# Reworking the a/b (decay and beta) projection into column-tiled matmuls plus a selection matmul, with the surrounding TensorE, ScalarE and VectorE schedule reordered

A Trainium2 kernel in raw Bass, reviewed for correctness before it was run.

## The reference

~~~python
import jax, jax.numpy as jnp
from jax import lax
import numpy as np
D_MODEL = 1024
BATCH = 1
SEQ = 256
DEPTH = 1
DEC_BATCH = 8
DEC_SEQ = 4
PAST_LEN = 2048
PAGE_SIZE = 128
N_META = 16
D_CONV = D_MODEL
CONV_W = 31
DN_HEADS = 8
DN_DK = 128
DN_DV = 128
DN_QK = DN_HEADS * DN_DK
DN_V = DN_HEADS * DN_DV
DN_QKV = 2 * DN_QK + DN_V
SHORT_W = 4
CHUNK = 64
O_GLU = 0
O_Q = O_GLU + 2 * D_CONV
O_K = O_Q + DN_QK
O_V = O_K + DN_QK
O_Z = O_V + DN_V
O_A = O_Z + DN_V
O_B = O_A + DN_HEADS
O_GATE = O_B + DN_HEADS
IN_COLS = O_GATE + 2 * D_MODEL
N_EXPERTS = 32
TOP_K = 4
D_FF = D_MODEL
SWIGLU_LIMIT = 7.0
SWIGLU_ALPHA = 1.702
MOE_BLOCK = 128
EPS = 1e-6
kernel_name = 'hybrid_conformer_gdn_moe_step'
def rmsnorm(x, w):
    xf = x.astype(jnp.float32)
    y = xf * lax.rsqrt(jnp.mean(xf * xf, axis=-1, keepdims=True) + EPS)
    return (y * w.astype(jnp.float32)).astype(x.dtype)
def layernorm(x, g, b):
    xf = x.astype(jnp.float32)
    mu = jnp.mean(xf, axis=-1, keepdims=True)
    var = jnp.mean(jnp.square(xf - mu), axis=-1, keepdims=True)
    y = (xf - mu) * lax.rsqrt(var + EPS) * g.astype(jnp.float32) + b.astype(jnp.float32)
    return y.astype(x.dtype)
def l2norm(x):
    xf = x.astype(jnp.float32)
    return xf * lax.rsqrt(jnp.sum(xf * xf, axis=-1, keepdims=True) + EPS)
def causal_dwconv(x_hist, w):
    C = x_hist.shape[-1]
    return lax.conv_general_dilated(
        x_hist, w.astype(x_hist.dtype)[:, None, :], window_strides=(1,), padding='VALID',
        dimension_numbers=('NWC', 'WIO', 'NWC'), feature_group_count=C)
def gated_delta_chunked(q, k, v, g, beta, S0):
    N, L, H, DK = q.shape
    DV = v.shape[-1]
    nc = L // CHUNK
    f32 = jnp.float32
    def to_chunks(t):
        t = t.astype(f32).reshape((N, nc, CHUNK, H) + t.shape[3:])
        return jnp.moveaxis(t, 3, 1)
    q, k, v, g, beta = [to_chunks(t) for t in (q, k, v, g, beta)]
    gc = jnp.cumsum(g, axis=-1)
    causal = jnp.tril(jnp.ones((CHUNK, CHUNK), dtype=bool))
    strict = jnp.tril(jnp.ones((CHUNK, CHUNK), dtype=bool), k=-1)
    diff = gc[..., :, None] - gc[..., None, :]
    decay = jnp.where(causal, jnp.exp(jnp.where(causal, diff, 0.0)), 0.0)
    kb = k * beta[..., None]
    m_low = jnp.where(strict, jnp.einsum('nhcid,nhcjd->nhcij', kb, k) * decay, 0.0)
    a_mat = m_low + jnp.eye(CHUNK, dtype=f32)
    rhs = jnp.concatenate([v * beta[..., None], kb * jnp.exp(gc)[..., None]], axis=-1)
    sol = lax.linalg.triangular_solve(a_mat, rhs, left_side=True, lower=True)
    u = sol[..., :DV]
    w = sol[..., DV:]
    qk = jnp.where(causal, jnp.einsum('nhcid,nhcjd->nhcij', q, k) * decay, 0.0)
    q_dec = q * jnp.exp(gc)[..., None]
    g_last = gc[..., -1]
    k_dec = k * jnp.exp(g_last[..., None] - gc)[..., None]
    def step(S, xs):
        u_c, w_c, qk_c, qd_c, kd_c, gl_c = xs
        v_new = u_c - jnp.einsum('nhid,nhde->nhie', w_c, S)
        o = jnp.einsum('nhid,nhde->nhie', qd_c, S) + jnp.einsum('nhij,nhje->nhie', qk_c, v_new)
        S = S * jnp.exp(gl_c)[..., None, None] + jnp.einsum('nhid,nhie->nhde', kd_c, v_new)
        return S, o
    xs = tuple(jnp.moveaxis(t, 2, 0) for t in (u, w, qk, q_dec, k_dec, g_last))
    S, o = lax.scan(step, S0, xs)
    o = jnp.transpose(o, (1, 0, 3, 2, 4)).reshape(N, L, H, DV)
    return o, S
def moe(xn, w_router, b_router, w_up, b_up, w_down, b_down):
    N, L, D = xn.shape
    T = N * L
    f32 = jnp.float32
    xf = xn.reshape(T, D)
    logits = (xf @ w_router + b_router).astype(f32)
    top_v, top_i = lax.top_k(logits, TOP_K)
    gates = jax.nn.softmax(top_v, axis=-1)
    A = T * TOP_K
    n_blocks = -(-A // MOE_BLOCK) + N_EXPERTS
    R = n_blocks * MOE_BLOCK
    flat_e = top_i.reshape(-1).astype(jnp.int32)
    order = jnp.argsort(flat_e)
    se = flat_e[order]
    stok = (order // TOP_K).astype(jnp.int32)
    sgate = gates.reshape(-1)[order]
    counts = jnp.bincount(flat_e, length=N_EXPERTS)
    padded = (counts + MOE_BLOCK - 1) // MOE_BLOCK * MOE_BLOCK
    pend = jnp.cumsum(padded)
    pstart = pend - padded
    start = jnp.cumsum(counts) - counts
    dest = pstart[se] + jnp.arange(A) - start[se]
    tok_pad = jnp.full((R,), T, dtype=jnp.int32).at[dest].set(stok)
    gate_pad = jnp.zeros((R,), f32).at[dest].set(sgate)
    block_e = jnp.minimum(jnp.searchsorted(pend, jnp.arange(n_blocks) * MOE_BLOCK, side='right'),
                          N_EXPERTS - 1)
    x_ext = jnp.concatenate([xf, jnp.zeros((1, D), xf.dtype)], axis=0)
    xb = x_ext[tok_pad].reshape(n_blocks, MOE_BLOCK, D)
    def expert_block(args):
        xblk, e = args
        hmid = xblk @ w_up[e] + b_up[e]
        hg = jnp.minimum(hmid[:, :D_FF], SWIGLU_LIMIT)
        hl = jnp.clip(hmid[:, D_FF:], -SWIGLU_LIMIT, SWIGLU_LIMIT)
        act = hg * jax.nn.sigmoid(SWIGLU_ALPHA * hg) * (hl + 1.0)
        return act @ w_down[e] + b_down[e]
    yb = lax.map(expert_block, (xb, block_e))
    contrib = yb.reshape(R, D).astype(f32) * gate_pad[:, None]
    y = jax.ops.segment_sum(contrib, tok_pad, num_segments=T + 1)[:T]
    return y.astype(xn.dtype).reshape(N, L, D)
def _layer(h, conf_hist, dn_hist, S0, front_pad, lp):
    (norm_mix, w_in, w_conf_dw, b_conf_dw, ln_conf_g, ln_conf_b, w_conf_out, b_conf_out,
     w_dn_conv, dn_a_log, dn_dt_bias, dn_norm_w, w_dn_out, w_out,
     norm_ffn, w_router, b_router, w_up, b_up, w_down, b_down) = lp
    N, L, _ = h.shape
    f32 = jnp.float32
    xn = rmsnorm(h, norm_mix)
    p = xn @ w_in
    u = p[..., O_GLU:O_GLU + D_CONV] * jax.nn.sigmoid(p[..., O_GLU + D_CONV:O_Q])
    u_hist = jnp.concatenate([conf_hist.astype(u.dtype), u], axis=1)
    c = causal_dwconv(u_hist, w_conf_dw) + b_conf_dw
    c = jax.nn.silu(layernorm(c, ln_conf_g, ln_conf_b))
    y_a = c @ w_conf_out + b_conf_out
    qkv_hist = jnp.concatenate([dn_hist.astype(p.dtype), p[..., O_Q:O_Z]], axis=1)
    qkv = jax.nn.silu(causal_dwconv(qkv_hist, w_dn_conv))
    q = l2norm(qkv[..., :DN_QK].reshape(N, L, DN_HEADS, DN_DK)) * (DN_DK ** -0.5)
    k = l2norm(qkv[..., DN_QK:2 * DN_QK].reshape(N, L, DN_HEADS, DN_DK))
    v = qkv[..., 2 * DN_QK:].reshape(N, L, DN_HEADS, DN_DV).astype(f32)
    beta = jax.nn.sigmoid(p[..., O_B:O_GATE].astype(f32))
    g = -jnp.exp(dn_a_log.astype(f32)) * jax.nn.softplus(p[..., O_A:O_B].astype(f32) + dn_dt_bias.astype(f32))
    back = (-(front_pad + L)) % CHUNK
    def pad(t):
        return jnp.pad(t, [(0, 0), (front_pad, back)] + [(0, 0)] * (t.ndim - 2))
    o, S = gated_delta_chunked(pad(q), pad(k), pad(v), pad(g), pad(beta), S0.astype(f32))
    o = o[:, front_pad:front_pad + L]
    o = o * lax.rsqrt(jnp.mean(o * o, axis=-1, keepdims=True) + EPS) * dn_norm_w.astype(f32)
    o = o * jax.nn.silu(p[..., O_Z:O_A].reshape(N, L, DN_HEADS, DN_DV).astype(f32))
    y_b = o.reshape(N, L, DN_V).astype(h.dtype) @ w_dn_out
    gate = jax.nn.sigmoid(p[..., O_GATE:])
    mixed = gate[..., :D_MODEL] * y_a + gate[..., D_MODEL:] * y_b
    h = h + mixed @ w_out
    h = h + moe(rmsnorm(h, norm_ffn), w_router, b_router, w_up, b_up, w_down, b_down)
    return h, u_hist[:, -(CONV_W - 1):], qkv_hist[:, -(SHORT_W - 1):], S
def setup_inputs(seed: int = 0) -> dict:
    key = jax.random.key(seed)
    ks = jax.random.split(key, 32)
    f32 = jnp.float32
    nrm = lambda k, shape, s: jax.random.normal(k, shape, f32) * s
    dt = jnp.exp(jax.random.uniform(ks[12], (DEPTH, DN_HEADS), f32, np.log(1e-3), np.log(1e-1)))
    return {
        'x_prompt': nrm(ks[0], (BATCH, SEQ, D_MODEL), 1.0),
        'x_sample': nrm(ks[1], (DEC_BATCH, DEC_SEQ, D_MODEL), 1.0),
        'state_conf_conv': nrm(ks[2], (DEPTH, DEC_BATCH, CONV_W - 1, D_CONV), 0.5),
        'state_dn_conv': nrm(ks[3], (DEPTH, DEC_BATCH, SHORT_W - 1, DN_QKV), 1.0),
        'state_dn_S': nrm(ks[4], (DEPTH, DEC_BATCH, DN_HEADS, DN_DK, DN_DV), 0.5),
        'meta_tokens': nrm(ks[5], (N_META, D_MODEL), 1.0),
        'norm_mix': 1.0 + nrm(ks[6], (DEPTH, D_MODEL), 0.02),
        'w_in': nrm(ks[7], (DEPTH, D_MODEL, IN_COLS), D_MODEL ** -0.5),
        'w_conf_dw': nrm(ks[8], (DEPTH, CONV_W, D_CONV), CONV_W ** -0.5),
        'b_conf_dw': nrm(ks[9], (DEPTH, D_CONV), 0.02),
        'ln_conf_g': 1.0 + nrm(ks[10], (DEPTH, D_CONV), 0.02),
        'ln_conf_b': nrm(ks[11], (DEPTH, D_CONV), 0.02),
        'w_conf_out': nrm(ks[13], (DEPTH, D_CONV, D_MODEL), D_CONV ** -0.5),
        'b_conf_out': nrm(ks[14], (DEPTH, D_MODEL), 0.02),
        'w_dn_conv': nrm(ks[15], (DEPTH, SHORT_W, DN_QKV), SHORT_W ** -0.5),
        'dn_a_log': jnp.log(jax.random.uniform(ks[16], (DEPTH, DN_HEADS), f32, 1.0, 16.0)),
        'dn_dt_bias': dt + jnp.log(-jnp.expm1(-dt)),
        'dn_norm_w': 1.0 + nrm(ks[17], (DEPTH, DN_DV), 0.02),
        'w_dn_out': nrm(ks[18], (DEPTH, DN_V, D_MODEL), DN_V ** -0.5),
        'w_out': nrm(ks[19], (DEPTH, D_MODEL, D_MODEL), D_MODEL ** -0.5),
        'norm_ffn': 1.0 + nrm(ks[20], (DEPTH, D_MODEL), 0.02),
        'w_router': nrm(ks[21], (DEPTH, D_MODEL, N_EXPERTS), D_MODEL ** -0.5),
        'b_router': nrm(ks[22], (DEPTH, N_EXPERTS), 0.01),
        'w_up': nrm(ks[23], (DEPTH, N_EXPERTS, D_MODEL, 2 * D_FF), D_MODEL ** -0.5),
        'b_up': nrm(ks[24], (DEPTH, N_EXPERTS, 2 * D_FF), 0.02),
        'w_down': nrm(ks[25], (DEPTH, N_EXPERTS, D_FF, D_MODEL), D_FF ** -0.5),
        'b_down': nrm(ks[26], (DEPTH, N_EXPERTS, D_MODEL), 0.02),
        'norm_final': 1.0 + nrm(ks[27], (D_MODEL,), 0.02),
    }
def reference(x_prompt, x_sample, state_conf_conv, state_dn_conv, state_dn_S, meta_tokens,
              norm_mix, w_in, w_conf_dw, b_conf_dw, ln_conf_g, ln_conf_b, w_conf_out, b_conf_out,
              w_dn_conv, dn_a_log, dn_dt_bias, dn_norm_w, w_dn_out, w_out,
              norm_ffn, w_router, b_router, w_up, b_up, w_down, b_down, norm_final):
    B = x_prompt.shape[0]
    meta = jnp.broadcast_to(meta_tokens[None].astype(x_prompt.dtype), (B, N_META, D_MODEL))
    hp = jnp.concatenate([meta, x_prompt], axis=1)
    hs = x_sample
    prompt_front = (-N_META) % CHUNK
    sample_front = (PAST_LEN - N_META) % CHUNK
    cp, dp, sp, cs, ds, ss = [], [], [], [], [], []
    for l in range(DEPTH):
        lp = (norm_mix[l], w_in[l], w_conf_dw[l], b_conf_dw[l], ln_conf_g[l], ln_conf_b[l],
              w_conf_out[l], b_conf_out[l], w_dn_conv[l], dn_a_log[l], dn_dt_bias[l], dn_norm_w[l],
              w_dn_out[l], w_out[l], norm_ffn[l], w_router[l], b_router[l], w_up[l], b_up[l],
              w_down[l], b_down[l])
        hp, c1, c2, c3 = _layer(
            hp, jnp.zeros((B, CONV_W - 1, D_CONV), hp.dtype), jnp.zeros((B, SHORT_W - 1, DN_QKV), hp.dtype),
            jnp.zeros((B, DN_HEADS, DN_DK, DN_DV), jnp.float32), prompt_front, lp)
        hs, d1, d2, d3 = _layer(hs, state_conf_conv[l], state_dn_conv[l], state_dn_S[l], sample_front, lp)
        cp.append(c1); dp.append(c2); sp.append(c3)
        cs.append(d1); ds.append(d2); ss.append(d3)
    y_prompt = rmsnorm(hp, norm_final)[:, N_META:]
    y_sample = rmsnorm(hs, norm_final)
    return (y_prompt, y_sample, jnp.stack(cp), jnp.stack(dp), jnp.stack(sp),
            jnp.stack(cs), jnp.stack(ds), jnp.stack(ss))
_drawn_inputs = setup_inputs
def setup_inputs(seed=0):
    import zlib
    import numpy as np
    out = dict(_drawn_inputs(seed))
    spreads = {}
    factors = {'b_up': 5.39, 'b_down': 6.266, 'norm_final': 3.094}
    for name, (base, spread) in spreads.items():
        noise = np.random.default_rng([zlib.crc32(name.encode()), seed]).standard_normal(out[name].shape)
        drawn = base * np.exp(spread * noise) if base else spread * noise
        out[name] = __import__('jax').numpy.asarray(drawn.astype(out[name].dtype))
    for name, factor in factors.items():
        out[name] = (out[name] * factor).astype(out[name].dtype)
    return out
~~~

## The kernel before

This version passed the check below.

Parts that the change does not touch are left out, as marked.

~~~python
import concourse.bass as bass
from concourse import mybir
from contextlib import ExitStack
import math
F32 = mybir.dt.float32
I32 = mybir.dt.int32
U32 = mybir.dt.uint32
ALU = mybir.AluOpType
ACT = mybir.ActivationFunctionType
AX = mybir.AxisListType
P = 128
D = 1024
KC = D // P
META = 16
SEQ = 256
NB, NS = 8, 4
PT = META + SEQ
T = PT + NB * NS
H = 8
CW = 31
CH = CW - 1
SW = 4
SH = SW - 1
UW = CH + PT + NB * (CH + NS)
QW = SH + PT + NB * (SH + NS)
NE = 32
TOPK = 4
SL = 32
G = P // SL
W = D // G
XB = ((T - META) * TOPK - NE) // SL
NT = NE + XB
NMORE = -(-(T - META) // SL) - 1
LAST = 6
FIXED = NE - LAST
N_INFO = 1 + NT + NE
HALF = 512
V_ROUND = 2
EPS = 1e-6
O_Z = 5120
O_A = 6144
O_GATE = 6160
BIG = 1e30
LEVELS = 7
R_DW, R_NMIX, R_BDW, R_LNG, R_LNB, R_BCO, R_DN = 0, 31, 32, 33, 34, 35, 36
R_NF = R_DN + 3 * SW
NROWS = R_NF + 1
WRING = 4
A_UH = WRING * 2048
A_SQ = A_UH
A_XNT = A_UH + KC * UW
A_PRE = A_XNT + KC * T
A_XN = A_PRE + 8 * QW
A_PROW = A_XN + 3 * D
A_CH = A_PROW + D
A_KN = A_PRE + 8 * QW
A_QO = A_KN + KC * T
A_DH = A_QO + 3072
A_S0 = 0
A_UNIT = 8192
A_PROJ = 16384
A_PACK = A_PROJ
ARENA = 24576
def steps(names):
    return {name: i + 1 for i, name in enumerate(names.split())}
PE_STEP = steps("spread sums rows u qk ktr vtr umtr zt1 v1 zt2 v2 zt3 v3 ks vnm sm qs vns os ot")
DVE_STEP = steps("gb sums dt_arg dt uu qk kd x0 x1 x2 x3 vmm s r o scaled out")
ACT_STEP = steps("packed exps dt vb zt1 zt2 zt3 oq vns root")
POOL_STEP = steps("const um kmask qmask0 um0 qmask um1 um2 um3 vm0 vm1")
def first(b):
    return isinstance(b, int) and b == 0
XROWS = [128, 128, 48]
HROWS = [128, 128, T - PT]
TS = slice(META, T)
# ... lines 75 to 80 left out
def build(nc, a):
    ctx = ExitStack()
    with ctx:
        def sb(name, shape, dt=F32):
            return ctx.enter_context(nc.sbuf_tensor(name, shape, dt))
        def sem(name):
            return ctx.enter_context(nc.semaphore(name))
# ... lines 88 to 163 left out
        S = u_s.rearrange("p (h n) -> p h n", h=H)
# ... lines 165 to 186 left out
        head_m, head_s, pair_m = const(8), const(4), const(2)
        seq_s = const(NB)
        tmask = const(NB * 32).rearrange("p (n t) -> p n t", n=NB)
        gb_tmp = const(32)
        gb_p = const(6).rearrange("p (a n) -> p a n", a=2)
        sums_p, ex_p, nbe_p = const(9), const(6), const(3)
        dec_s = const(NB * H)
        egc, nbe = const(8), const(8)
        o_ss, o_rstd = small(18), small(18)
        square = heads(aflat[:, 1024:2048], P)
        def o_tok(c):
            return qkv[:, 16:24, h_cols(c)]
        proj = arena[:, A_PROJ:A_PROJ + 8192].rearrange("p (k n) -> p k n", k=KC)
        wout = arena[:, A_UNIT:A_UNIT + 8192].rearrange("p (k n) -> p k n", k=KC)
        sq = arena[:, A_SQ:A_SQ + KC * T].rearrange("p (k n) -> p k n", k=KC)
        part_sums = [temps[:, T * i:T * (i + 1)] for i in range(2)]
        mu = temps[:, 1024:1024 + T]
        rsc = temps[:, 1024 + T:1024 + 2 * T]
        sqh = [temps[:, T * i:T * (i + 1)] for i in range(3)]
        norms = [arena[:, o:o + KC * T].rearrange("p (k n) -> p k n", k=KC) for o in (A_UH, A_KN)]
        nfin = aflat[:, 0:1024]
        nfin_q = aflat[:, 1024:1024 + W]
        qflat = qkv[:, :, :].rearrange("p k n -> p (k n)")
        xn2 = qflat[:, 0:3072].rearrange("p (c n) -> p c n", c=3)
        xn2T = zs
        lg = temps[:, 0:96].rearrange("p (c n) -> p c n", c=3)
        oh = temps[:, 128:512].rearrange("p (c r n) -> p c r n", c=3, r=TOPK)
        ohm = temps[:, 512:896].rearrange("p (c r n) -> p c r n", c=3, r=TOPK)
        gmat = temps[:, 2688:2688 + 3 * G * NE].rearrange("p (c q n) -> p c q n", c=3, q=G)
        rt = [temps[:, 1024 + 96 * i:1120 + 96 * i].rearrange("p (c n) -> p c n", c=3) for i in range(9)]
        cnt, nbx, xs = (temps[:, 2048 + 32 * i:2080 + 32 * i] for i in range(3))
        mask4 = temps[:, 1024:1024 + 4 * NE].rearrange("p (c n) -> p c n", c=4)
        cum = temps[:, 2304:2336]
        off0 = temps[:, 2336:2339].unsqueeze(2)
        cmp = temps[:, 3072:3072 + NE * NMORE].rearrange("p (e m) -> p e m", m=NMORE)
        ixf = temps[:, 2400:2424].rearrange("p (c n) -> p c n", c=3)
        info = temps[0:1, 2464:2464 + N_INFO]
        tcmp = zs[:, :, :].rearrange("p k n -> p (k n)")[:, 0:(NT + 1) * NE].rearrange("p (t e) -> p t e", e=NE)
        etab = temps[:, 2160:2160 + NT + 1]
        moe_off = [3072]
        def moe_q(n):
# ... lines 228 to 250 left out
        psum = ctx.enter_context(nc.psum_tensor("psum", [P, 4096], F32))
# ... lines 252 to 290 left out
        def _(sp):
# ... lines 292 to 296 left out
            sp.dma_start(nrow, a["norm_mix"].rearrange("a (k n) -> (a k) n", k=KC)).then_inc(s["x_in"], 16)
            def glu_load(pair):
                for j, col in enumerate((256 * pair, D + 256 * pair)):
                    slot = 2 * (pair % 2) + j
# ... lines 301 to 312 left out
            for pair in (2, 3):
                sp.wait_ge(s["win_used"], 2 * (pair - 1))
                glu_load(pair)
            sp.dma_start(wab[:, :, :], w_in_v[:, :, O_A:O_GATE]).then_inc(s["small_in"], 16)
            sp.dma_start(alog, a["dn_a_log"].to_broadcast((P, H))).then_inc(s["small_in"], 16)
            sp.dma_start(dtb, a["dn_dt_bias"].to_broadcast((P, H))).then_inc(s["small_in"], 16)
# ... lines 319 to 321 left out
            def win_group(it, col0, weights=w_in_v, first_ring=False):
                for j in range(WRING):
                    sp.wait_ge(s["win_used"], 2 * (j // 2) + 6 if first_ring else WRING * it + j - (WRING - 1))
                    sp.dma_start(wring[:, j, :, :], weights[:, :, bass.ds(col0 + 256 * j, 256)]).then_inc(win_in[j], 16)
            win_group(2, O_Z, first_ring=True)
# ... lines 327 to 338 left out
            for b, q in ((0, 0), (0, 1), (0, 2), (0, 3), (1, 0), (1, 1)):
                cols = slice(2048 * b + 512 * q, 2048 * b + 512 * (q + 1))
                sp.dma_start(a["dp"][0, 0][:, cols], qout[32 * q:32 * q + SH, b, :]).then_inc(s["qkv_tail_out"], 16)
                sp.dma_start(a["ds"][0].rearrange("n t d -> (n t) d")[:, cols], qout[32 * q + SH:32 * q + 27, b, :]
                             ).then_inc(s["qkv_tail_out"], 16)
# ... lines 344 to 395 left out
        def _(pool):
# ... lines 397 to 401 left out
            def keep(v, pattern, base, cm):
                then(nc.gpsimd.affine_select(out=v, in_=v, compare_op=ALU.is_ge, fill=0.0, base=base,
                                             pattern=pattern, channel_multiplier=cm))
            for v, c in ((ident, 0.0), (ones, 1.0), (causal, 1.0), (lmask, 0.0)):
                nc.gpsimd.memset(v[:], c)
            for v, c in ((c_eps, EPS), (c_one, 1.0), (c_epsq, P * EPS)):
                nc.gpsimd.memset(v, c)
            nc.gpsimd.iota(iota_t, pattern=[[1, iota_t.shape[1]]], base=0, channel_multiplier=0,
                           allow_small_or_imprecise_dtypes=True)
            for q in range(P // NE):
                then(nc.gpsimd.iota(ecol[NE * q:NE * (q + 1)], pattern=[[0, 1]], base=0, channel_multiplier=1,
                                    allow_small_or_imprecise_dtypes=True))
            then(nc.gpsimd.affine_select(out=ident[:], in_=ident[:], compare_op=ALU.not_equal, fill=1.0, base=0,
                                         pattern=[[-1, P]], channel_multiplier=1))
            nc.gpsimd.memset(wait_scratch, 0.0).then_inc(s["const_ready"], 1)
            keep(causal[:], [[1, P]], 0, -1)
            for lev in range(LEVELS):
                b = 1 << lev
                v = lmask[:, lev, :].rearrange("p (n a b) -> p n a b", a=2, b=b)[:, :, 1, :]
                then(nc.gpsimd.memset(v, 1.0))
                keep(v, [[-2 * b, P // (2 * b)], [0, b]], 0, 1)
                keep(v, [[2 * b, P // (2 * b)], [0, b]], b - 1, -1)
            nc.gpsimd.tensor_tensor(strict[:], causal[:], ident[:], ALU.subtract)
            nc.gpsimd.tensor_scalar(neg[:], causal[:], -1.0, BIG, ALU.add, ALU.mult).then_inc(s["const_ready"], 1)
            pool.wait_ge(s["win_used"], 6)
            pool.dma_start(a["cs"][0, :, 0:CH - NS, :], a["state_conf_conv"][0, :, NS:CH, :]
                           ).then_inc(s["sampleconf_out"], 16)
            u_samples = uh[:, :, CH + PT:UW].rearrange("p k (n t) -> p k n t", n=NB)
            conf_samples = acc[:, :, PT:T].rearrange("p k (n t) -> p k n t", n=NB)
            def per_channel(row):
                return pcol[:, :, bass.ds(row, 1)].unsqueeze(3).to_broadcast((P, KC, NB, NS))
            pool.wait_ge(s["u_ready"], KC)
            pool.wait_ge(s["job_evac"], 13)
            nc.gpsimd.tensor_tensor(conf_samples, u_samples[:, :, :, 0:NS], per_channel(R_DW), ALU.mult
                                    ).then_inc(s["samp_chain"], 1)
            pool.wait_ge(s["samp_chain"], 1)
            nc.gpsimd.tensor_tensor(conf_samples, conf_samples, per_channel(R_BDW), ALU.add).then_inc(s["samp_chain"], 1)
            with pool.Fori(1, CW) as tap:
                pool.wait_ge(s["samp_chain"], tap * 2)
                nc.gpsimd.tensor_tensor(samp, u_samples[:, :, :, bass.ds(tap, NS)], per_channel(tap + R_DW), ALU.mult
                                        ).then_inc(s["samp_chain"], 1)
                pool.wait_ge(s["samp_chain"], tap * 2 + 1)
                nc.gpsimd.tensor_tensor(conf_samples, conf_samples, samp, ALU.add).then_inc(s["samp_chain"], 1)
            pool.wait_ge(s["win_bank_free"], 2 + 12)
            pool.wait_ge(s["router_in"], 48)
            nc.gpsimd.tensor_scalar(zs[:, :, TS], zs[:, :, TS], dnw, None, ALU.mult).then_inc(s["zs_ready"], 1)
            def blocks(v, w):
                n = P // w
# ... lines 450 to 467 left out
            nc.gpsimd.tensor_copy(spread[:, 0, :].rearrange("p (h t) -> p h t", h=H),
                                  ident[0:48, 32:48].unsqueeze(1).to_broadcast((48, H, META)))
            nc.gpsimd.tensor_copy(spread[:, 1, :].rearrange("p (j t) -> p j t", j=4),
                                  ident[0:48, 0:32].unsqueeze(1).to_broadcast((48, 4, 32)))
# ... lines 472 to 490 left out
            def packed_level(lev):
                parts = slice(0, 3) if lev < 2 else slice(0, 1)
                if lev == 0:
                    pool.wait_ge(s["packed_dve"], DVE_STEP["uu"])
                    pool.wait_ge(s["packed_pe"], PE_STEP["rows"])
                else:
                    pool.wait_ge(s["packed_pe"], PE_STEP["umtr"] if lev == 1 else PE_STEP["zt%d" % (lev - 1)])
# ... lines 498 to 576 left out
        def _(pe):
            mm = nc.tensor.matmul
            pe.wait_ge(s["const_ready"], 1)
            def turn_many(b, parts):
                for src, col in parts:
# ... lines 582 to 586 left out
            for c in range(3):
                R = XROWS[c]
# ... lines 589 to 592 left out
            for c in range(3):
                R = XROWS[c]
# ... lines 595 to 600 left out
            def history_turns():
# ... lines 602 to 608 left out
                for g in range(2):
                    pe.wait_ge(s["job_evac"], KC + 2 + g)
                    turn_many(bank[4 + g], [(dhrow[:, P * k:P * (k + 1)], 24 * (k % 12)) for k in range(12 * g, 12 * g + 12)])
            def win_step(it, j, rhs, cols=slice(0, T), halves=None):
                for f, (slot, half) in enumerate(halves or ((j, 0), (j, 1))):
                    pe.wait_ge(win_in[slot], it * 16 + 16)
                    for k in range(KC):
                        if first(it) and j == 0 and f == 0:
                            pe.wait_ge(s["job_evac"], k + 1)
                        last = mm(bank[2 * (j % 2) + f][:, 0:cols.stop - cols.start], wring[:, slot, k, P * half:P * (half + 1)],
                                  rhs[:, k, cols], start=(k == 0), stop=(k == KC - 1))
                last.then_inc(s["win_used"], 1)
            def win_round(it, steps=range(WRING), cols=slice(0, T)):
                for j in steps:
                    pe.wait_ge(s["win_bank_free"], it * WRING + (j + 1))
                    win_step(it, j, xnT, cols)
            def glu_round(it):
                for j in range(WRING):
                    pe.wait_ge(s["win_bank_free"], it * WRING + (j + 1))
                    pair = 2 * (j // 2)
                    win_step(it, j, xnT, halves=((pair, j % 2), (pair + 1, j % 2)))
                    if it == 0 and j == 0:
                        param_turns()
            def l2_sums(step):
                for n in range(4 * step, 4 * step + 4):
                    pe.wait_ge(s["l2_sq"], n + 1)
                    if n >= 4:
                        pe.wait_ge(s["l2_root"], n - 3)
                    mm(bank[4 + n % 4][:, 0:T], ones[:], sqh[n % 3], start=True, stop=True).then_inc(s["l2_sum"], 1)
            glu_round(0)
            history_turns()
            glu_round(1)
            with pe.Fori(2, 4) as it:
                win_round(it, cols=TS)
            pe.wait_ge(s["small_in"], 48)
            for c, (rows, cols) in enumerate((((0, 128), h_cols(0)), ((0, 128), h_cols(1)), ((0, 32), h_cols(2)),
                                              ((32, 48), slice(0, META)))):
                for k in range(KC):
                    last = mm(bank[6][rows[0]:rows[1], 16 * min(c, 2):16 * min(c, 2) + 16], xnT[:, k, cols], wab[:, k, :],
                              start=(k == 0), stop=(k == KC - 1), skip_group_check=True)
            last.then_inc(s["ab_done"], 1)
            win_round(4, range(0, 2), TS)
            def channel_sums(i):
                pe.wait_ge(s["ln_parts"], i + 1)
                mm(bank[4 + i][:, 0:T], ones[:], part_sums[i], start=True, stop=True).then_inc(s["sum_done"], 1)
            channel_sums(0)
            win_round(4, range(2, WRING), TS)
            channel_sums(1)
            pe.wait_ge(s["ab_ready"], 1)
            for g in range(2):
                for k in range(4 * g, 4 * g + 4):
                    last = nc.tensor.transpose(bank[6 + g][0:62, P * (k % 4):P * (k % 4 + 1)], utail[:, k, :], ident[:])
                last.then_inc(s["tail_t_done"], 1)
            with pe.Fori(5, 7) as it:
                win_round(it)
            pe.wait_ge(s["tail_evac"], 2)
            for j in range(WRING):
                pe.wait_ge(s["win_bank_free"], 7 * WRING + (j + 1))
                win_step(7, j, xnT)
                l2_sums(j)
            def turn_tails():
                pe.wait_ge(s["win_bank_free"], 34)
                for k in range(24):
                    b, r = divmod(k, 16)
                    q, i = divmod(r, 4)
                    last = mm(bank[5 + b][32 * q:32 * (q + 1), P * i:P * (i + 1)], qtail[:, k, :], ident[:], start=True, stop=True,
                              skip_group_check=True)
                    if k in (15, 23):
                        last.then_inc(s["tail_t_done"], 1)
            def conf_half(m):
                j, f = divmod(m, 2)
                if f == 0:
# ... lines 681 to 686 left out
                for k in range(KC):
                    last = mm(bank[7][:, 0:N2], wring[:, j, k, P * f:P * (f + 1)], acc[:, k, TS],
                              start=(k == 0), stop=(k == KC - 1))
                last.then_inc(s["job_done"], 1)
# ... lines 691 to 801 left out
            for c in range(2):
# ... lines 803 to 806 left out
                if c == 0:
                    pe.wait_ge(s["rates_ready"], 1)
                    pe.wait_ge(s["const_ready"], 2)
                    pe.wait_ge(s["win_bank_free"], 34)
                    small_sums(0)
# ... lines 812 to 968 left out
            def turn_h(c, ks, bk, ready):
                R = HROWS[c]
# ... lines 971 to 1011 left out
            mm(bank[5][:, 3 * NE:4 * NE], ones[0:HROWS[2], :], mask4[0:HROWS[2], 2, :], start=False, stop=True,
               skip_group_check=True).then_inc(s["pos_done"], 1)
            def groups(v):
                return v.rearrange("p (v q n) -> p v q n", v=2, q=G)
# ... lines 1016 to 1190 left out
        def _(act):
            fn = nc.scalar.activation
            n = [0]
            def then(ins):
                n[0] += 1
                ins.then_inc(s["act_chain"], 1)
                act.wait_ge(s["act_chain"], n[0])
            act.wait_ge(s["const_ready"], 1)
            fn(wait_scratch, c_one, ACT.Sqrt)
            act.wait_ge(s["x_in"], 16 * 5)
            for c in range(3):
                R = XROWS[c]
                then(fn(squares[0:R, c % 2, :], xrow[0:R, c, :], ACT.Square, accum_out=ss[0:R, c:c + 1]))
                fn(rstd[0:R, c:c + 1], ss[0:R, c:c + 1], ACT.Sqrt, bias=c_eps[0:R], scale=1.0 / D).then_inc(s["rstd_ready"], 1)
            fn(credit[:, 0:1], c_one, ACT.Copy).then_inc(s["win_bank_free"], 1)
            fn(credit[:, 1:2], c_one, ACT.Copy).then_inc(s["win_bank_free"], 1)
            def history_copies():
                for t in range(2):
# ... lines 1209 to 1215 left out
                for g in range(2):
                    act.wait_ge(s["job_done"], 8 + g)
                    fn(dh[:, 12 * g:12 * g + 12, :], bank[4 + g][:, 0:288].rearrange("p (k n) -> p k n", k=12), ACT.Copy
                       ).then_inc(s["job_evac"], 1)
            for it in range(2):
                if it:
                    history_copies()
                for j in range(WRING):
                    act.wait_ge(s["win_used"], it * WRING + (j + 1))
                    bv, bg = bank[2 * (j % 2)], bank[2 * (j % 2) + 1]
                    k = it * WRING + j
                    fn(uh[:, bass.ds(k, 1), CH:CH + PT], bv[:, 0:PT].unsqueeze(1), ACT.Copy)
                    fn(uh[:, bass.ds(k, 1), CH + PT:UW].rearrange("p a (n t) -> p (a n) t", n=NB)[:, :, CH:CH + NS],
                       tok2(bv), ACT.Copy)
                    fn(acc[:, bass.ds(k, 1), :], bg[:, 0:T].unsqueeze(1), ACT.Sigmoid).then_inc(s["win_bank_free"], 1)
            def silu_step(v):
                act.wait_ge(s["conv_ready"], v * 2 + 2)
                fn(qkv[:, bass.ds(v * 2, 2), :], qkv[:, bass.ds(v * 2, 2), :], ACT.Silu).then_inc(s["silu_done"], 1)
            def qkv_copies(it, steps=range(WRING)):
                for j in steps:
                    act.wait_ge(s["win_used"], it * WRING + (5 * WRING + j + 1))
                    for f in range(2):
                        src = bank[2 * (j % 2) + f]
                        k = it * 8 + (2 * j + f)
                        fn(pre[:, 2 * j + f, SH:SH + PT], src[:, 0:PT], ACT.Copy)
                        fn(pre[:, 2 * j + f, SH + PT:QW].rearrange("p (n t) -> p n t", n=NB)[:, :, SH:SH + NS],
                           tok2(src), ACT.Copy).then_inc(s["qkv_copied"], 1)
                        fn(qtail[:, bass.ds(k, 1), 0:SH], src[:, PT - SH:PT].unsqueeze(1), ACT.Copy)
                        last = fn(qtail[:, bass.ds(k, 1), SH:SH + NB * SH].rearrange("p a (n t) -> p (a n) t", n=NB),
                                  tok2(src)[:, :, NS - SH:NS], ACT.Copy)
                    last.then_inc(s["win_bank_free"], 1)
            def silu_round(it):
                for j in range(WRING):
                    silu_step(it * WRING + j)
            for j in range(WRING):
                act.wait_ge(s["win_used"], 2 * WRING + j + 1)
                for f in range(2):
                    last = fn(zs[:, 2 * j + f, TS], bank[2 * (j % 2) + f][:, 0:N2], ACT.Silu)
                last.then_inc(s["win_bank_free"], 1)
            def gate_round(it, steps=range(WRING)):
                for j in steps:
                    act.wait_ge(s["win_used"], (3 + it) * WRING + j + 1)
                    last = fn(gate[:, it * 8 + 2 * j, TS], bank[2 * (j % 2)][:, 0:N2], ACT.Sigmoid)
                    last = fn(gate[:, it * 8 + 2 * j + 1, TS], bank[2 * (j % 2) + 1][:, 0:N2], ACT.Sigmoid)
                    last.then_inc(s["win_bank_free"], 1)
            gate_round(0)
            for k in range(KC):
                act.wait_ge(s["u_ready"], k + 1)
                fn(utail[:, k, 0:CH], uh[:, k, CH + PT - CH:CH + PT], ACT.Copy)
                fn(utail[:, k, CH:62].rearrange("p (n t) -> p n t", n=NB), sample_u(k)[:, :, CH:CH + NS], ACT.Copy)
            gate_round(1, range(0, 2))
            act.wait_ge(s["ab_ready"], 1)
            then(fn(gw2, gw1, ACT.Exp, scale=-1.0))
            fn(alog, alog, ACT.Exp)
            fn(gw2, gw2, ACT.Ln, bias=c_one).then_inc(s["rates_act"], 1)
            act.wait_ge(s["centered"], 1)
            fn(sq[:, :, :], acc[:, :, :], ACT.Square).then_inc(s["squared"], 1)
            gate_round(1, range(2, WRING))
            act.wait_ge(s["sum_done"], 2)
            then(fn(rsc, bank[5][:, 0:T], ACT.Ln, bias=c_eps, scale=1.0 / D))
            fn(rsc, rsc, ACT.Exp, scale=-0.5).then_inc(s["ln_std"], 1)
            act.wait_ge(s["scaled"], 1)
            for k in range(KC):
                fn(acc[:, k, :], acc[:, k, :], ACT.Silu, bias=pcol[:, k, R_LNB:R_LNB + 1],
                   scale=pcol[:, k, R_LNG:R_LNG + 1]).then_inc(s["conf_act"], 1)
            with act.Fori(0, 2) as it:
                qkv_copies(it)
                silu_round(it)
            for j in range(WRING):
                qkv_copies(V_ROUND, (j,))
                for i in range(4 * j, 4 * j + 4):
                    act.wait_ge(s["l2_sum"], i + 1)
                    fn(norms[i // 8][:, i % 8, :], bank[4 + i % 4][:, 0:T], ACT.Ln, bias=c_epsq if i < H else c_eps,
                       scale=float(P) if i < H else 1.0).then_inc(s["l2_root"], 1)
            act.wait_ge(s["l2_root"], 16)
            for i in (1, 0):
# ... lines 1292 to 1294 left out
            def packed_copies():
                act.wait_ge(s["tail_out"], 16 * (NB + 1))
                act.wait_ge(s["l2_scaled"], 16)
                for dst, first_head in ((k_p, H), (v_p, 2 * H)):
                    fn(dst[:, 0, :].rearrange("p (h t) -> p h t", h=H), qkv[:, first_head:first_head + H, 0:META], ACT.Copy)
                for dst, first_head in ((k_p[:, 1:3, :], H), (v_p[:, 1:3, :], 2 * H), (q_p, 0)):
                    last = fn(dst.rearrange("p g (j t) -> p (g j) t", j=4), qkv[:, first_head:first_head + H, h_cols(2)],
                              ACT.Copy)
                packed(last)
            def packed_exps():
                act.wait_ge(s["packed_dve"], DVE_STEP["sums"])
                fn(ex_p, sums_p[:, 0:6], ACT.Exp)
                act.wait_ge(s["packed_pe"], PE_STEP["rows"])
                act.wait_ge(s["packed_dve"], DVE_STEP["dt_arg"])
                packed(fn(dec_s, bank[6][:, P:3 * P].rearrange("p (a t) -> p a t", t=NS)[:, :, NS - 1], ACT.Exp))
                packed(fn(dt_p, dt_p, ACT.Exp))
            def packed_values():
                act.wait_ge(s["packed_pe"], PE_STEP["vtr"])
                packed(fn(vb_p, bank[6][:, 0:3 * P].rearrange("p (a n) -> p a n", a=3), ACT.Copy))
            def packed_zt(lev):
                parts = 3 if lev == 1 else 1
                act.wait_ge(s["packed_pe"], PE_STEP["zt%d" % lev])
                packed(fn(dt_p[:, 0:parts, :], bank[4][:, 0:P * parts].rearrange("p (a n) -> p a n", a=parts), ACT.Copy))
            def sample_old_outputs():
                act.wait_ge(s["packed_pe"], PE_STEP["qs"])
# ... lines 1320 to 1404 left out
            def row_root(c, h_count):
                R = HROWS[c]
# ... lines 1407 to 1414 left out
            def copy_logits(i, c, bk):
                act.wait_ge(s["lg_done"], 5 if c == 1 else i + 1)
                fn(ltr[:, n_cols(c)], bk[:, 0:HROWS[c]], ACT.Copy).then_inc(s["lt_ready"], 1)
            row_root(0, 2)
            row_root(2, 3)
# ... lines 1420 to 1429 left out
            def copy_xg(b):
                act.wait_ge(s["gathered"], b + 1)
                fn(xg, bank[0][:, 0:W], ACT.Copy).then_inc(s["xg_copied"], 1)
            def copy_actt(b):
                act.wait_ge(s["actt_done"], b + 1)
                fn(actT, bank[4][:, 0:W].rearrange("p (j n) -> p j n", n=P), ACT.Copy).then_inc(s["actt_ready"], 1)
            def sigmoid(b):
                act.wait_ge(s["hg_ready"], b + 1)
# ... lines 1438 to 1487 left out
        def _(dve):
# ... lines 1489 to 1503 left out
            for c in range(3):
                R = XROWS[c]
                dve.wait_ge(s["rstd_ready"], c + 1)
                then(v.reciprocal(rstd[0:R, c:c + 1], rstd[0:R, c:c + 1]))
                v.tensor_scalar(scales[0:R, c, :], ident[0:R, :], rstd[0:R, c:c + 1], None, ALU.mult).then_inc(s["scales_ready"], 1)
            dve.wait_ge(s["job_done"], 2)
            for c in range(3):
                R = XROWS[c]
# ... lines 1512 to 1539 left out
            CLINKS = 2 * (CW - 1)
            with dve.Fori(0, KC // 2) as it:
                pair = []
                for i in range(2):
                    k = it * 2 + i
                    dve.wait_ge(s["win_bank_free"], it * 2 + (i + 3))
                    up = uh[:, bass.ds(k, 1), CH:CH + PT]
                    v.tensor_tensor(up, up, acc[:, bass.ds(k, 1), 0:PT], ALU.mult)
                    us = uh[:, bass.ds(k, 1), CH + PT:UW].rearrange("p a (n t) -> p (a n) t", n=NB)[:, :, CH:CH + NS]
                    v.tensor_tensor(us, us, acc[:, bass.ds(k, 1), PT:T].rearrange("p a (n t) -> p (a n) t", n=NB), ALU.mult
                                    ).then_inc(s["u_ready"], 1)
                    src = uh[:, bass.ds(k, 1), :]
                    pair.append((lambda tap, k=k: one(pcol[:, bass.ds(k, 1), R_DW + tap:R_DW + tap + 1]),
                                 (one(acc[:, bass.ds(k, 1), 0:PT]), lambda tap, src=src: one(src[:, :, tap:tap + PT]))))
                dve.wait_ge(s["u_ready"], it * 2 + 2)
                taps(CW, pair, it * CLINKS, s["conf_done"],
                     [one(pcol[:, bass.ds(it * 2 + i, 1), R_BDW:R_BDW + 1]) for i in range(2)])
            def chunk_sums(i, src):
                v.tensor_reduce(part_sums[i].unsqueeze(2), src[:, :, :].rearrange("p k n -> p n k"), AX.X, ALU.add
                                ).then_inc(s["ln_parts"], 1)
            dve.wait_ge(s["conf_done"], KC)
            dve.wait_ge(s["samp_chain"], 2 * CW)
            chunk_sums(0, acc)
            dve.wait_ge(s["ab_done"], 1)
            for c in range(3):
                R = XROWS[c]
                last = v.tensor_copy(abt[0:R, c, :], bank[6][0:R, 16 * c:16 * c + 16])
            then(last)
            v.tensor_tensor(abt[:, :, 0:8], abt[:, :, 0:8], dtb.unsqueeze(1).to_broadcast((P, 3, H)), ALU.add)
            then(v.tensor_scalar(abt[:, :, 8:16], abt[:, :, 8:16], -1.0, None, ALU.mult))
            then(v.tensor_scalar(gw1, abt, -1.0, None, ALU.mult))
            then(v.tensor_tensor(gw1, gw1, abt, ALU.max))
            v.tensor_scalar(abt, abt, 0.0, None, ALU.max).then_inc(s["ab_ready"], 1)
            dve.wait_ge(s["sum_done"], 1)
            then(v.tensor_scalar(mu, bank[4][:, 0:T], 1.0 / D, None, ALU.mult))
            v.tensor_tensor(acc[:, :, :], acc[:, :, :], mu.unsqueeze(1).to_broadcast((P, KC, T)), ALU.subtract
                            ).then_inc(s["centered"], 1)
            dve.wait_ge(s["squared"], 1)
            chunk_sums(1, sq)
            dve.wait_ge(s["ln_std"], 1)
            v.tensor_tensor(acc[:, :, :], acc[:, :, :], rsc.unsqueeze(1).to_broadcast((P, KC, T)), ALU.mult
                            ).then_inc(s["scaled"], 1)
            dve.wait_ge(s["rates_act"], 1)
            dve.wait_ge(s["ab_ready"], 1)
            v.tensor_tensor(lbeta, abt[:, :, 8:16], gw2[:, :, 8:16], ALU.add)
            then(v.tensor_tensor(g_t, abt[:, :, 0:8], gw2[:, :, 0:8], ALU.add))
            stt(g_t, g_t, -1.0, alog.unsqueeze(1).to_broadcast((P, 3, H)), ALU.mult, ALU.mult).then_inc(s["rates_ready"], 1)
            for g in range(2):
                dve.wait_ge(s["tail_t_done"], g + 1)
                v.tensor_copy(uout[:, 512 * g:512 * (g + 1)], bank[6 + g][0:62, :]).then_inc(s["tail_evac"], 1)
            QLINKS = 2 + 4 * (SW - 1)
            QBASE = KC // 2 * CLINKS
            def short_conv(it, j):
                pair = []
                base = it * (4 * QLINKS) + (QBASE + j // 2 * QLINKS)
                for i in (j, j + 1):
                    k = it * 8 + i
                    dve.wait_ge(s["qkv_copied"], it * 8 + (i + 1))
                    hist = pre[:, i, SH + PT:QW].rearrange("p (n t) -> p n t", n=NB)
                    v.tensor_copy(hist[:, :, 0:SH], dh[:, bass.ds(k, 1), :].rearrange("p a (n t) -> p (a n) t", n=NB)
                                  ).then_inc(s["conv_chain"], 1)
                    dst = qkv[:, bass.ds(k, 1), :]
                    pair.append((lambda tap, i=i: pcol[:, i, bass.ds(it + (R_DN + 3 * tap), 1)],
                                 (one(dst[:, :, 0:PT]), lambda tap, i=i: pre[:, i, tap:tap + PT]),
                                 (dst[:, :, PT:T].rearrange("p a (n t) -> p (a n) t", n=NB),
                                  lambda tap, hist=hist: hist[:, :, tap:tap + NS])))
                dve.wait_ge(s["conv_chain"], base + 2)
                taps(SW, pair, base + 2, s["conv_ready"])
            def l2_scale(i):
                dve.wait_ge(s["l2_inv"], 2 - i)
# ... lines 1610 to 1617 left out
            def conf_evac(*ms):
                for m in ms:
                    dve.wait_ge(s["job_done"], 9 + m + 1)
                    stt(gate[:, m, TS], bank[7][:, 0:N2], pcol[:, m, R_BCO:R_BCO + 1], gate[:, m, TS],
                        ALU.add, ALU.mult).then_inc(s["conf_mm_evac"], 1)
            def tails_out():
# ... lines 1624 to 1627 left out
            dve.wait_ge(s["win_bank_free"], 2 + 20)
            dve.wait_ge(s["const_ready"], 2)
            def packed(ins):
                ins.then_inc(s["packed_dve"], 1)
# ... lines 1632 to 1648 left out
            def packed_decay():
                dve.wait_ge(s["packed_pe"], PE_STEP["rows"])
                for i in range(3):
                    last = v.tensor_scalar(dt_p[:, i, :], bank[6][:, P * i:P * (i + 1)], sums_p[:, 6 + i:7 + i], 0.0,
# ... lines 1653 to 1751 left out
            for c in range(2):
# ... lines 1753 to 1755 left out
                eye = ident[:].unsqueeze(1)
                def pair(i):
                    return bank[3 + i][:, :].rearrange("p (h a n) -> p a h n", h=2, a=2)
                if c == 0:
# ... lines 1760 to 1849 left out
            for m in range(KC):
                dve.wait_ge(s["y_mm_done"], m + 1)
                then(v.tensor_tensor(gate[:, KC + m, TS], bank[m % 2][:, 0:N2], gate[:, KC + m, TS], ALU.mult))
                v.tensor_tensor(gate[:, m, TS], gate[:, m, TS], gate[:, KC + m, TS], ALU.add).then_inc(s["y_mm_evac"], 1)
            dve.wait_ge(s["router_in"], 64)
            v.memset(qsel, 0.0)
# ... lines 1856 to 1893 left out
            for c, turned, bk in ((0, 3, bank[6]), (2, 4, bank[7]), (1, 6, bank[2])):
                R = HROWS[c]
# ... lines 1896 to 1969 left out
            def activate(b, turned):
                dve.wait_ge(s["up_used"], b * KC + KC)
                h0 = bank[2][:, 0:W]
                h1 = bank[2][:, W:2 * W] if G == 4 else bank[3][:, 0:W]
                v.tensor_scalar(hg, h0, 7.0, None, ALU.min).then_inc(s["hg_ready"], 1)
                v.tensor_scalar(hl, h1, 7.0, -7.0, ALU.min, ALU.max).then_inc(s["hid_read"], 1)
                if turned is not None:
                    copy_xgt(turned)
# ... lines 1978 to 2041 left out
_INS = ['x_prompt', 'x_sample', 'state_conf_conv', 'state_dn_conv', 'state_dn_S', 'meta_tokens', 'norm_mix', 'w_in',
# ... lines 2043 to 2045 left out
_OUTS = {'y_prompt': (1, 256, 1024), 'y_sample': (8, 4, 1024), 'cp': (1, 1, 30, 1024), 'dp': (1, 1, 3, 3072),
         'sp': (1, 1, 8, 128, 128), 'cs': (1, 8, 30, 1024), 'ds': (1, 8, 3, 3072), 'ss': (1, 8, 8, 128, 128)}
def kernel(**inputs):
# ... lines 2049 to 2053 left out
    for name in _INS:
        v = _np.ascontiguousarray(inputs[name])
        arrays[f"in_{name}"] = v
        args[name] = nc.dram_tensor(f"in_{name}", v.shape, mybir.dt.from_np(v.dtype), kind="ExternalInput").ap()
    for name, shape in _OUTS.items():
        args[name] = nc.dram_tensor(f"out_{name}", shape, F32, kind="ExternalOutput").ap()
# ... lines 2060 to 2063 left out
~~~

## The change

The 32 narrow matmuls that produced the 16 a/b columns token by token are replaced by eight wide ones. Each uses a pair of weight chunks as a 32-column stationary operand and accumulates in one of the four 32-partition quadrants of PSUM bank 6. ScalarE copies that transposed partial result to SBUF. Four short matmuls against a 0/1 matrix `absel` then add the four useful row groups and turn the result back to token-major form in bank 7. The layer-norm sums, gate steps and tail transposes are reordered so that TensorE stays busy during the extra round trip.

~~~diff
--- before.py
+++ after.py
@@ -201,8 +201,10 @@
         sq = arena[:, A_SQ:A_SQ + KC * T].rearrange("p (k n) -> p k n", k=KC)
         part_sums = [temps[:, T * i:T * (i + 1)] for i in range(2)]
         mu = temps[:, 1024:1024 + T]
         rsc = temps[:, 1024 + T:1024 + 2 * T]
+        abT = temps[:, 1664:1664 + T]
+        absel = temps[:, 4912:4928]
         sqh = [temps[:, T * i:T * (i + 1)] for i in range(3)]
         norms = [arena[:, o:o + KC * T].rearrange("p (k n) -> p k n", k=KC) for o in (A_UH, A_KN)]
         nfin = aflat[:, 0:1024]
         nfin_q = aflat[:, 1024:1024 + W]
@@ -421,8 +423,11 @@
                 then(nc.gpsimd.memset(v, 1.0))
                 keep(v, [[-2 * b, P // (2 * b)], [0, b]], 0, 1)
                 keep(v, [[2 * b, P // (2 * b)], [0, b]], b - 1, -1)
             nc.gpsimd.tensor_tensor(strict[:], causal[:], ident[:], ALU.subtract)
+            then(nc.gpsimd.tensor_tensor(absel, ident[:, 0:16], ident[:, 48:64], ALU.add))
+            for j in (64, 112):
+                then(nc.gpsimd.tensor_tensor(absel, absel, ident[:, j:j + 16], ALU.add))
             nc.gpsimd.tensor_scalar(neg[:], causal[:], -1.0, BIG, ALU.add, ALU.mult).then_inc(s["const_ready"], 1)
             pool.wait_ge(s["win_used"], 6)
             pool.dma_start(a["cs"][0, :, 0:CH - NS, :], a["state_conf_conv"][0, :, NS:CH, :]
                            ).then_inc(s["sampleconf_out"], 16)
@@ -640,26 +645,33 @@
             glu_round(1)
             with pe.Fori(2, 4) as it:
                 win_round(it, cols=TS)
             pe.wait_ge(s["small_in"], 48)
+            for k in range(KC):
+                j, pair = k % 4, slice(k - k % 2, k - k % 2 + 2)
+                last = mm(bank[6][32 * j:32 * (j + 1), 0:T], wab[:, pair, :].rearrange("p k n -> p (k n)"), xnT[:, k, :],
+                          start=(k < 4), stop=(k >= 4), skip_group_check=True)
+            last.then_inc(s["ab_done"], 1)
+            win_round(4, range(0, 2), TS)
+            pe.wait_ge(s["ab_ready"], 1)
+            pe.wait_ge(s["const_ready"], 2)
             for c, (rows, cols) in enumerate((((0, 128), h_cols(0)), ((0, 128), h_cols(1)), ((0, 32), h_cols(2)),
                                               ((32, 48), slice(0, META)))):
-                for k in range(KC):
-                    last = mm(bank[6][rows[0]:rows[1], 16 * min(c, 2):16 * min(c, 2) + 16], xnT[:, k, cols], wab[:, k, :],
-                              start=(k == 0), stop=(k == KC - 1), skip_group_check=True)
+                last = mm(bank[7][rows[0]:rows[1], 16 * min(c, 2):16 * min(c, 2) + 16], abT[:, cols], absel,
+                          start=True, stop=True, skip_group_check=True)
             last.then_inc(s["ab_done"], 1)
-            win_round(4, range(0, 2), TS)
             def channel_sums(i):
                 pe.wait_ge(s["ln_parts"], i + 1)
                 mm(bank[4 + i][:, 0:T], ones[:], part_sums[i], start=True, stop=True).then_inc(s["sum_done"], 1)
+            win_round(4, range(2, 3), TS)
             channel_sums(0)
-            win_round(4, range(2, WRING), TS)
-            channel_sums(1)
-            pe.wait_ge(s["ab_ready"], 1)
+            win_round(4, range(3, WRING), TS)
+            pe.wait_ge(s["ab_ready"], 2)
             for g in range(2):
                 for k in range(4 * g, 4 * g + 4):
                     last = nc.tensor.transpose(bank[6 + g][0:62, P * (k % 4):P * (k % 4 + 1)], utail[:, k, :], ident[:])
                 last.then_inc(s["tail_t_done"], 1)
+            channel_sums(1)
             with pe.Fori(5, 7) as it:
                 win_round(it)
             pe.wait_ge(s["tail_evac"], 2)
             for j in range(WRING):
@@ -1258,20 +1270,22 @@
                     last = fn(gate[:, it * 8 + 2 * j, TS], bank[2 * (j % 2)][:, 0:N2], ACT.Sigmoid)
                     last = fn(gate[:, it * 8 + 2 * j + 1, TS], bank[2 * (j % 2) + 1][:, 0:N2], ACT.Sigmoid)
                     last.then_inc(s["win_bank_free"], 1)
             gate_round(0)
+            act.wait_ge(s["ab_done"], 1)
+            fn(abT, bank[6][:, 0:T], ACT.Copy).then_inc(s["ab_ready"], 1)
             for k in range(KC):
                 act.wait_ge(s["u_ready"], k + 1)
                 fn(utail[:, k, 0:CH], uh[:, k, CH + PT - CH:CH + PT], ACT.Copy)
                 fn(utail[:, k, CH:62].rearrange("p (n t) -> p n t", n=NB), sample_u(k)[:, :, CH:CH + NS], ACT.Copy)
-            gate_round(1, range(0, 2))
-            act.wait_ge(s["ab_ready"], 1)
+            gate_round(1, range(0, 3))
+            act.wait_ge(s["ab_ready"], 2)
             then(fn(gw2, gw1, ACT.Exp, scale=-1.0))
             fn(alog, alog, ACT.Exp)
             fn(gw2, gw2, ACT.Ln, bias=c_one).then_inc(s["rates_act"], 1)
             act.wait_ge(s["centered"], 1)
             fn(sq[:, :, :], acc[:, :, :], ACT.Square).then_inc(s["squared"], 1)
-            gate_round(1, range(2, WRING))
+            gate_round(1, range(3, WRING))
             act.wait_ge(s["sum_done"], 2)
             then(fn(rsc, bank[5][:, 0:T], ACT.Ln, bias=c_eps, scale=1.0 / D))
             fn(rsc, rsc, ACT.Exp, scale=-0.5).then_inc(s["ln_std"], 1)
             act.wait_ge(s["scaled"], 1)
@@ -1559,12 +1573,12 @@
                                 ).then_inc(s["ln_parts"], 1)
             dve.wait_ge(s["conf_done"], KC)
             dve.wait_ge(s["samp_chain"], 2 * CW)
             chunk_sums(0, acc)
-            dve.wait_ge(s["ab_done"], 1)
+            dve.wait_ge(s["ab_done"], 2)
             for c in range(3):
                 R = XROWS[c]
-                last = v.tensor_copy(abt[0:R, c, :], bank[6][0:R, 16 * c:16 * c + 16])
+                last = v.tensor_copy(abt[0:R, c, :], bank[7][0:R, 16 * c:16 * c + 16])
             then(last)
             v.tensor_tensor(abt[:, :, 0:8], abt[:, :, 0:8], dtb.unsqueeze(1).to_broadcast((P, 3, H)), ALU.add)
             then(v.tensor_scalar(abt[:, :, 8:16], abt[:, :, 8:16], -1.0, None, ALU.mult))
             then(v.tensor_scalar(gw1, abt, -1.0, None, ALU.mult))
@@ -1579,9 +1593,9 @@
             dve.wait_ge(s["ln_std"], 1)
             v.tensor_tensor(acc[:, :, :], acc[:, :, :], rsc.unsqueeze(1).to_broadcast((P, KC, T)), ALU.mult
                             ).then_inc(s["scaled"], 1)
             dve.wait_ge(s["rates_act"], 1)
-            dve.wait_ge(s["ab_ready"], 1)
+            dve.wait_ge(s["ab_ready"], 2)
             v.tensor_tensor(lbeta, abt[:, :, 8:16], gw2[:, :, 8:16], ALU.add)
             then(v.tensor_tensor(g_t, abt[:, :, 0:8], gw2[:, :, 0:8], ALU.add))
             stt(g_t, g_t, -1.0, alog.unsqueeze(1).to_broadcast((P, 3, H)), ALU.mult, ALU.mult).then_inc(s["rates_ready"], 1)
             for g in range(2):
~~~

## The check

The check is the build for the chip, then a run in the instruction-level simulator with its race detector on. The run must end, and the outputs must be finite and agree with the reference within bounds. The ways it can end:

A. it passes
B. a data race: two accesses to the same memory (SBUF, PSUM or DRAM) that nothing orders, a PSUM bank conflict among them
C. a semaphore race: a wait that different increments can meet, or an increment or clear that is not ordered with a wait and can change what the wait sees
D. deadlock or hang: instructions wait on each other for ever, whether the build finds the cycle, the simulator stops, or the run times out
E. NaN or inf turns up in an output or on the way
F. wrong values: finite, but they differ from the reference by more than the check allows
G. a read of memory that was never written or still holds another tile's data, or an access out of bounds
H. the build refuses the kernel: no space, an operand or instruction that the hardware rules do not allow, or a check of the builder such as low-precision accumulation
I. the chip stops the program with an error

## The review, before the run

**Algebra of the new projection.** For chunk k, the stationary operand is `wab[:, pair, :]` and the output quadrant is `j = k % 4`.
- Even k has its own weights in the first 16 rows of the quadrant, and odd k in the last 16.
- The useful rows are therefore 0–15 (k=0,4), 48–63 (k=1,5), 64–79 (k=2,6) and 112–127 (k=3,7).
- `absel` adds `ident` columns 0, 48, 64 and 112, each 16 wide, which matches exactly.
- The other rows hold finite cross products that are multiplied by zero. All 128×304 elements of bank 6 are written, so nothing unwritten reaches `abT`.

**Accumulation bits.** `start=(k < 4)` opens each quadrant once, and k=4..7 add to it. The Trainium skill's PSUM page says that a starting matmul clears bits per bank and written quadrant. The starts for k=1..3 therefore leave quadrant 0 alone. The selection matmuls are single start/stop writes to disjoint outputs. N=304 fits one bank.

**`ab_done`.** TensorE alone increments it, to 1 after bank 6 and to 2 after bank 7. ScalarE waits for 1 and VectorE for 2.

**`ab_ready`.** It now has two incrementing engines. ScalarE's `abT` copy makes it 1 and VectorE's final `ALU.max` makes it 2. VectorE's increment follows `ab_done` 2, which TensorE gives only after `pe.wait_ge(s["ab_ready"], 1)`. The order is fixed, and no wait can be met by the wrong increment. All the old waits that are shown moved to 2.

**Banks 6 and 7.**
- ScalarE's read of bank 6 and VectorE's read of bank 7 both precede `pe.wait_ge(s["ab_ready"], 2)`, which guards the tail transposes into both banks.
- Bank 7 is new at this point. Its earlier setup contents appear to be drained before the selection matmuls. Some of those lines are hidden.

**`win_bank_free`.** It stands at 2+8+4+4 = 18 after `gate_round(0)`.
- `win_round(4)` waits for 17, 18, 19 and 20.
- 19 comes from `gate_round(1)` step 0, which follows the `utail` copies in ScalarE order. The later transposes of `utail` are therefore still ordered.
- Step 3 waits for 20, which is step 1's evacuation of banks 2 and 3.
- Round 5 starts at 21, from step 2.

**Deadlock.**
- ScalarE's wait for `ab_done` 1 needs only round 3 and `small_in`.
- The selection needs that copy and Pool's constants. Pool sets `const_ready` 2 before its first wait on `win_used`.
- ScalarE's step 2 needs `win_used` 19, which TensorE gives before any wait for `ab_ready` 2.
- VectorE needs `sum_done` 1, and `channel_sums(0)` needs only `ln_parts` 1, which precedes the `ab_done` wait.
- ScalarE's step 3 follows `centered`. `win_round(4, 3)` needs only credit 20, already given by step 1.
- `channel_sums(1)` follows transposes that depend on `ab_ready` 2, not on `squared`. No cycle appears.

**`absel`.** Its three Pool additions go through `then`. The later `neg` instruction raises `const_ready` to 2, and TensorE waits for 2. The initial `ident` is finished under `then` as well.

**Scratch in `temps`.** This deserves the least trust.
- `abT` takes columns 1664–1967. The visible neighbours are `part_sums` (0–607), `mu` and `rsc` (1024–1631) and `sqh` (0–911), so there is no overlap.
- The router views that overlap it (`rt`, `mask4`) come much later, after TensorE has consumed `abT`.
- `absel` takes 4912–4927 from startup until the selection. The width of `temps` and the places of `samp`, `utail` and `squares` are not shown. A clash with one of them would be a race or corruption.

**Shapes.** An output of 32 rows at partition 32j already occurs in `turn_tails`, and 16 rows at partition 32 occurred in the old a/b code. VectorE reads `bank[7][0:R, 16c:16c+16]` with R of 128, 128 and 48, all written.

**Numerics.** Everything stays fp32. Only the summation order changes, plus a pass through a 0/1 matrix.

A 0.75, B 0.10, C 0.02, D 0.02, E 0.01, F 0.03, G 0.04, H 0.02, I 0.01

Forecast: A

## The result

The version passed the check. It also gave the right result on a Trainium2 chip.

## Which parts matter

Each of these was run through the same check:

- the change without its part at lines 425 to 650 (from `nc.gpsimd.tensor_scalar(neg[:], causal[:], -1.0, BIG, ALU.add, ALU.mul`) of the kernel before: deadlocked ("DeadlockException: Deadlock detected! / simulate(): machine quiescent with 52 timeline(s) still parked — deadlock: /   core 0 I-12851: parked on SemWait { wait: SyncWait { sync_type: semaphore, id: 135, ant_name: Some("ab_ready"), wait_mode: sem_ge_imm, wait_value: Some(2), wait_reg: None }, receive_overhead_ns: 8 }")
- the change without its part at lines 654 to 662 (from `channel_sums(0)`) of the kernel before: passed the check
- the change without its part at lines 1563 to 1583 (from `dve.wait_ge(s["ab_done"], 1)`) of the kernel before: failed with a data race ("PsumBankConflict: PSUM bank conflict (core 0): DVE READ(psum) and the earlier Activation READ(psum) both use PSUM bank 6, partitions 0-31, and nothing orders them: the earlier instruction is Activation instruction #68 and engine DVE is only synchronized with Activation instructions through #63. Two engines may not access one 2048-byte PSUM bank within the same 32-partition quadrant at the same time, reads included and whether or not their bytes overlap (here partitions 0-127 on Activation and 0-127 on DVE): the bank is one single-ported RAM per partition")

## Why

The version passed, and two of the three runs with a part left out failed at the new handoffs between engines.

**`ab_done` counts two stages.** TensorE raises it to 1 after the eight wide matmuls into bank 6 and to 2 after the selection matmuls into bank 7. Between the two stands `pe.wait_ge(s["ab_ready"], 1)`, which only ScalarE's `fn(abT, bank[6][:, 0:T], ACT.Copy).then_inc(s["ab_ready"], 1)` can meet at that point. A VectorE that waits for 2 therefore starts after ScalarE has left bank 6.

With the VectorE part left out, VectorE waited for `ab_done` 1 and read bank 6. Both readers were then released by the same increment, and the check reported a bank conflict between "DVE READ(psum)" and "Activation READ(psum)" on bank 6. Two reads were enough.

**`ab_ready` has two incrementing engines in a fixed order.** VectorE's increment on the `ALU.max` line stands behind `dve.wait_ge(s["ab_done"], 2)`, and TensorE gives that 2 only after `ab_ready` 1. So 1 always means that `abT` is copied, and 2 that VectorE has also read bank 7.

With the TensorE and Pool part left out, the old block raised `ab_done` once. In VectorE's order the wait for `ab_done` 2 comes before its `ab_ready` increment. VectorE never passed it, `ab_ready` stayed at 1, and the run stopped with a wait for 2 on `ab_ready`. The message does not name the waiting engine; TensorE and ScalarE both have such a wait.

**The tail transposes write banks 6 and 7.** In the new order they come before `channel_sums(1)`, so `pe.wait_ge(s["ab_ready"], 2)` keeps them off VectorE's read of bank 7. Waiting for 1 there would leave that read and the transposes unordered (not run).

The run that restored the old order, with a wait for 1, passed. There `channel_sums(1)` comes first and waits for `ln_parts` 2. VectorE gives that in its second `chunk_sums`, after the `ab_ready` increment, so the order holds anyway. Moving `channel_sums(1)` and raising the wait belong together. TensorE's new split of round 4, left out in that same run, was not needed for it to pass.

**Credits.** `win_bank_free` stands at 2 + 8 + 4 + 4 = 18 after `gate_round(0)`. Steps 2 and 3 of round 4 wait for 19 and 20, from ScalarE's steps 0 and 1. ScalarE's step 2 needs `win_used` 19, which TensorE gives before its wait for `ab_ready` 2, so the two engines do not hold each other.

**Values.** Chunk `k` goes to quadrant `k % 4`. Even chunks are useful in the first 16 rows and odd ones in the last 16: rows 0, 48, 64 and 112 onward. `absel` adds exactly those `ident` columns. The foreign rows are finite and meet zeros.

`start=(k < 4)` opens each of the four quadrants once. With `start=(k == 0)`, quadrants 1 to 3 would depend on the `has_written` bits that earlier matmuls left, adding onto older data only where those are set (not run).

**Not settled.** No run varied `absel`, the row choice or the start flags; the run without them deadlocked. That columns 1664–1967 and 4912–4927 of `temps` are free rests on the pass and on the views printed above.

## On a chip

The version also gave the right result on a Trainium2 chip, so the question left by the simulator is answered for that run. The Trainium skill, "PSUM — Partial Sum Buffer", says that `has_written` bits clear per bank and quadrant and that two engines reading one bank and quadrant at the same time collide, which are the two rules this change leans on. Nothing shown covers repeated runs or speed.

## The review in hindsight

The forecast of A was right. Two steps decided it. One followed `ab_ready` as a semaphore with two incrementing engines and found the chain that fixes their order. The other derived the rows 0, 48, 64 and 112 and matched them with `absel`.

The two failing runs land on handoffs that the review had named: the two-stage `ab_done`, and VectorE's increment behind it.

Two small gaps remain. The review lists `mask4` among the router views that overlap `abT`; it covers columns 1024–1151 and does not, though the last three `rt` views do. The review also says that `pe.wait_ge(s["ab_ready"], 2)` guards the tail transposes, but not why the old value of 1 could have stayed in the old order. There `channel_sums(1)` came first, and its `ln_parts` wait already implied that VectorE had read the a/b bank. The passing run shows it, and VectorE's code order would have shown it beforehand.

## What to carry to other kernels

When a stage is inserted between a producer and its old consumer, recount every wait on the semaphores involved. Here, in the run without VectorE's part, the consumer's old threshold and old bank let it read bank 6 beside the new middle stage, and two reads were already a PSUM conflict.

If a semaphore gains a second incrementing engine and either engine's increment could meet one of its waits, find the chain that makes one increment always come first. When a matmul is moved earlier or later on TensorE, check whether its own wait was silently ordering the instructions behind it.
